# A change to a kernel

A Trainium2 kernel in Tile for eight cores. Each change is traced through the code before it is run; then its result is given, and at the end why.

## The inputs

From the reference program:

~~~python
D_MODEL = 1024
BATCH = 1
SEQ = 1024
DEPTH = 1
N_MIXERS = 2
N_HYENA_LAYERS = (DEPTH + N_MIXERS - 1) // N_MIXERS
N_NA_LAYERS = DEPTH // N_MIXERS
GRID_W = 64
RMS_EPS = 1e-6
HY_SHORT_CONV = 3
HY_EMB_DIM = 33
HY_N_BANDS = (HY_EMB_DIM - 1) // 2
HY_FILTER_WIDTH = 64
HY_FAST_DECAY_PCT = 0.3
HY_SLOW_DECAY_PCT = 1.5
HY_DECAY_TARGET = 1e-2
NA_HEADS = 16
NA_HEAD_DIM = D_MODEL // NA_HEADS
NA_KH = 8
NA_KW = 16
FFN_HIDDEN = -(-8 * D_MODEL // (3 * 256)) * 256
kernel_name = "hybrid_hyena_natten_encoder"
_drawn_inputs = setup_float32
def setup_float32(seed: int = 0) -> dict:
    key = jax.random.key(0)
    ks = iter(jax.random.split(key, 40))
    nrm = lambda shape, scale: scale * jax.random.normal(next(ks), shape, jnp.float32)
    D, F, NH, NN = D_MODEL, FFN_HIDDEN, N_HYENA_LAYERS, N_NA_LAYERS
    base_decay = jnp.abs(jnp.linspace(math.log(HY_DECAY_TARGET) / HY_SLOW_DECAY_PCT,
                                      math.log(HY_DECAY_TARGET) / HY_FAST_DECAY_PCT, D, dtype=jnp.float32))
    return {
        "x": nrm((BATCH, SEQ, D), 1.0),
        "norm_mix": 1.0 + nrm((DEPTH, D), 0.02),
        "norm_ffn": 1.0 + nrm((DEPTH, D), 0.02),
        "norm_final": 1.0 + nrm((D,), 0.02),
        "hy_w_in": nrm((NH, D, 3 * D), D ** -0.5),
        "hy_b_in": nrm((NH, 3 * D), 0.02),
        "hy_conv_w": nrm((NH, HY_SHORT_CONV, 3 * D), HY_SHORT_CONV ** -0.5),
        "hy_conv_b": nrm((NH, 3 * D), 0.02),
        "hy_f_w1": nrm((NH, HY_EMB_DIM, HY_FILTER_WIDTH), HY_EMB_DIM ** -0.5),
        "hy_f_b1": nrm((NH, HY_FILTER_WIDTH), 0.02),
        "hy_f_w2": nrm((NH, HY_FILTER_WIDTH, HY_FILTER_WIDTH), HY_FILTER_WIDTH ** -0.5),
        "hy_f_b2": nrm((NH, HY_FILTER_WIDTH), 0.02),
        "hy_f_w3": nrm((NH, HY_FILTER_WIDTH, HY_FILTER_WIDTH), HY_FILTER_WIDTH ** -0.5),
        "hy_f_b3": nrm((NH, HY_FILTER_WIDTH), 0.02),
        "hy_f_freq": 1.0 + nrm((NH, HY_FILTER_WIDTH), 0.02),
        "hy_f_wout": nrm((NH, HY_FILTER_WIDTH, 2 * D), HY_FILTER_WIDTH ** -0.5),
        "hy_decay": base_decay * (1.0 + nrm((NH, 2, D), 0.05)),
        "hy_skip": nrm((NH, D), 0.5),
        "hy_w_out": nrm((NH, D, D), D ** -0.5),
        "hy_b_out": nrm((NH, D), 0.02),
        "na_w_qkv": nrm((NN, D, 3 * D), D ** -0.5),
        "na_b_qkv": nrm((NN, 3 * D), 0.02),
        "na_rpb": nrm((NN, NA_HEADS, 2 * NA_KH - 1, 2 * NA_KW - 1), 0.02),
        "na_w_o": nrm((NN, D, D), D ** -0.5),
        "na_b_o": nrm((NN, D), 0.02),
        "ffn_w_gate": nrm((DEPTH, D, F), D ** -0.5),
        "ffn_w_up": nrm((DEPTH, D, F), D ** -0.5),
        "ffn_w_down": nrm((DEPTH, F, D), F ** -0.5),
    }
def setup_float32(seed=0):
    import zlib
    import numpy as np
    out = dict(_drawn_inputs(seed))
    spreads = {}
    factors = {'norm_mix': 3.148,
     'norm_ffn': 12.898,
     'norm_final': 8.961,
     'hy_b_in': 3.52,
     'hy_conv_b': 3.364,
     'hy_f_b1': 8.0,
     'hy_f_b2': 8.0,
     'hy_f_b3': 8.0,
     'hy_f_freq': 8.0,
     'hy_decay': 3.354,
     'hy_b_out': 22.552}
    for name, (base, spread) in spreads.items():
        noise = np.random.default_rng([zlib.crc32(name.encode()), seed]).standard_normal(out[name].shape)
        drawn = base * np.exp(spread * noise) if base else spread * noise
        out[name] = __import__('jax').numpy.asarray(drawn.astype(out[name].dtype))
    for name, factor in factors.items():
        out[name] = (out[name] * factor).astype(out[name].dtype)
    return out
def setup_inputs():
    return {k: jnp.asarray(v).astype(jnp.bfloat16) for k, v in setup_float32(0).items()}
~~~

## The kernel

This version passes the check below.

~~~python
import numpy as np
import ml_dtypes
from concourse import mybir
import concourse.bass as bass
from concourse.replica_groups import get_cc_xor_peer_info
BF = mybir.dt.bfloat16
F32 = mybir.dt.float32
ACT = mybir.ActivationFunctionType
ALU = mybir.AluOpType
EPS = 1e-6
ALL = [list(range(8))]
TWO_PI = 6.283185
MAGIC = 12582912.0
C8 = ("core_a", "core_b", "hbm")
NF = 6
SETS = ((0, 80), (80, 128))
GROUPS = ((0, 4), (4, 8))
def input_shard_spec():
    return {
        "hy_decay": (None, None, C8),
        "hy_skip": (None, C8),
        "ffn_w_gate": (None, None, "hbm"),
        "ffn_w_up": (None, None, "hbm"),
        "ffn_w_down": (None, "hbm", None),
    }
def _consts():
    bf = ml_dtypes.bfloat16
    n = np.arange(512)[:, None].astype(np.float64)
    j = np.arange(512)[None, :].astype(np.float64)
    th = np.pi * (2 * n + 1) * (4 * j + 1) / 4096.0
    mp = np.cos(th) + np.sin(th)
    mm = np.cos(th) - np.sin(th)
    perm = np.concatenate([np.arange(0, 512, 2), np.arange(1, 512, 2)])
    th1 = np.pi * (perm[:, None] + 1.0) * (4 * j + 1) / 2048.0
    cc, ss = np.cos(th1), np.sin(th1)
    def chunk(m):
        return m.reshape(4, 128, 512).transpose(1, 0, 2)
    fwd = np.stack([chunk(mp), chunk(mm)], axis=1)
    filt = np.stack([chunk(cc), chunk(ss)], axis=1)
    inv = np.stack([chunk(mp.T), chunk(mm.T)], axis=1)
    pos = np.concatenate([perm + 1, 1023 - perm])
    pos[1023] = 0
    L = 1024
    t = np.linspace(0.0, 1.0, L, dtype=np.float32).astype(np.float64)
    w = 2.0 * np.pi * np.arange(L) / L
    bands = np.linspace(1e-4, 15, 16)
    feat = np.concatenate([t[:, None], np.cos(bands[None] * w[:, None]), -np.sin(bands[None] * w[:, None])], axis=1)
    feat = feat[pos].T
    fe = np.zeros((97, 512), np.float32)
    fe[0:33] = feat[:, 0:512]
    fe[64:97] = feat[:, 512:1024]
    c0 = np.zeros((128, 80), np.float32)
    c0[:, 0:8] = -t[pos].reshape(8, 128).T
    p = np.arange(128)
    c0[:, 8] = np.where(p % 2 == 0, 1.0, -1.0)
    c0[:, 9] = -c0[:, 8]
    c0[:, 10] = EPS
    c0[:, 16:80] = np.eye(128).astype(bf).view(np.float32)
    return dict(
        fwd=np.ascontiguousarray(fwd).astype(bf),
        filt=np.ascontiguousarray(filt).astype(bf),
        inv=np.ascontiguousarray(inv).astype(bf),
        c0=c0,
        fe=fe,
    )
def kernel(tc, ins, outs):
    nc = tc.nc
    K = _consts()
    dr = {k: nc.inline_tensor(v, name="cst_" + k) for k, v in K.items()}
    out = outs[0]
    class Ordered:
        def __init__(self, eng):
            self.eng = eng
        def __getattr__(self, name):
            f = getattr(self.eng, name)
            return lambda *a, **k: tc.keep_in_program_order(f(*a, **k))
    vec, act, pool, pe = Ordered(nc.vector), Ordered(nc.scalar), Ordered(nc.gpsimd), Ordered(nc.tensor)
    sb = tc.alloc_tile_pool(name="sb", bufs=1)
    tmp = tc.alloc_tile_pool(name="tmp", bufs=2)
    psA = tc.alloc_tile_pool(name="psA", bufs=4, space=bass.MemoryType.PSUM)
    psB = tc.alloc_tile_pool(name="psB", bufs=1, space=bass.MemoryType.PSUM)
    psC = tc.alloc_tile_pool(name="psC", bufs=1, space=bass.MemoryType.PSUM)
    psE = tc.alloc_tile_pool(name="psE", bufs=1, space=bass.MemoryType.PSUM)
    psD = tc.alloc_tile_pool(name="psD", bufs=1, space=bass.MemoryType.PSUM)
    turn = [0]
    def bank(name, shape=(128, 512), dt=F32, pool=None):
        if pool is None:
            turn[0] += 1
            pool = (psA, psB, psA, psC, psA, psE, psA, psD)[turn[0] % 8]
        return pool.tile(list(shape), dt, tag="b", name=name)
    def bankB(name, shape=(128, 512), dt=F32):
        return bank(name, shape, dt, psB)
    share = {
        "y1": "hh", "x1T": "hh", "xr": "ha", "h2X": "E", "aT": "win", "prr": "sq0", "prs": "sq1", "PQ": "muk", "GR": "hm01",
        "prx": "hm01", "of": "muk", "x2g": "R1", "sq3": "R2", "x1g": "v", "sqT": "sq2", "sq3t": "s", "sq4": "v", "sq5": "x0g", "sq6": "R1", "sq7": "R2",
        "c0a": "rbc1", "c0b": "muk", "c0c": "ha", "wd0": "filt", "wd1": "fwd", "oall0": "xT0", "oall1": "xT1",
    }
    def T(shape, dt, name):
        return sb.tile(list(shape), dt, name=name, tag=share.get(name, name))
    def after(inst, *deps):
        for d in deps:
            tc.add_manual_dep(inst.ins, d.ins.name, mybir.DependencyInfo(mybir.DependencyClass.Sync, mybir.DependencyReason.DATA), reason="hold")
    def load(out_, in_, *deps):
        d = nc.sync.dma_start(out=out_, in_=in_)
        tc.keep_in_program_order(d)
        after(d, *deps)
        return d
    mm, tr = pe.matmul, pe.transpose
    act.preload_act_table(ACT.Exp)
    w1d = T([128, 64], BF, "w1d")
    vec.memset(w1d[:], 0.0)
    warm = T([128, 512], BF, "warm")
    vec.memset(warm[:], 1.0)
    rowsM = [T([1, 128], BF, "rowsM%d" % i) for i in range(4)]
    rowsG = T([8, 128], BF, "rowsG")
    w2d = T([128, 64], BF, "w2d")
    w3d = T([128, 64], BF, "w3d")
    rowsB = T([16, 128], BF, "rowsB")
    rowsL = T([24, 128], BF, "rowsL")
    wout2 = T([128, 2, 128], BF, "wout2")
    dec = T([128, 2, 128], BF, "dec")
    cI = T([128, 80], F32, "cI")
    feat = T([97, 512], F32, "feat")
    class SP:
        dma_start = staticmethod(lambda out, in_: load(out, in_))
    def rowm(eng, i):
        k = ("hy_f_freq", "hy_f_b1", "hy_f_b2", "hy_f_b3")[i]
        eng.dma_start(out=rowsM[i][:].rearrange("p (h c) -> p h c", h=2), in_=ins[k][0:1, :].unsqueeze(1).broadcast_to([1, 2, 64]))
    def stack(eng, w, k, n):
        for h in range(2):
            eng.dma_start(out=w[64 * h:64 * h + n, :], in_=ins[k][0])
    rowm(pool, 0)
    pool.dma_start(out=w1d[64:97, :], in_=ins["hy_f_w1"][0])
    pool.dma_start(out=w1d[0:33, :], in_=ins["hy_f_w1"][0])
    load(dec[:], ins["hy_decay"][0:1].broadcast_to([128, 2, 128]))
    act.dma_start(out=cI[:], in_=dr["c0"][:, :])
    act.dma_start(out=rowsG[:], in_=ins["norm_mix"].rearrange("o (c p) -> (o c) p", p=128))
    act.dma_start(out=feat[:], in_=dr["fe"][:, :])
    win = T([128, 8, 3, 128], BF, "win")
    wv = ins["hy_w_in"][0].rearrange("(k p) (g c) -> p k g c", p=128, g=3)
    xT = [T([128, 4, 1024], BF, "xT%d" % i) for i in range(2)]
    xv = ins["x"][0]
    xc = lambda c: xT[c // 4][:, c % 4, :]
    def loadx(i):
        tc.keep_in_program_order(nc.sync.dma_start_transpose(out=xT[i // 2][:, 2 * (i % 2):2 * (i % 2) + 2, :], in_=xv[:, 256 * i:256 * i + 256]))
    loadx(0)
    chp = bass.ds(nc.gpsimd.partition_id() * 128, 128)
    for k in range(8):
        pool.dma_start(out=win[:, k], in_=wv[:, k, :, chp])
    for h in range(2):
        pool.dma_start(out=wout2[64 * h:64 * h + 64], in_=ins["hy_f_wout"][0].rearrange("w (d c) -> w d c", d=2)[:, :, chp])
    rowm(SP, 1)
    rowm(SP, 2)
    rowm(SP, 3)
    stack(SP, w2d, "hy_f_w2", 64)
    loadx(1)
    stack(SP, w3d, "hy_f_w3", 64)
    pid = nc.sync.partition_id()
    offA = nc.s_assert_within(pid * 64 + (pid >> 2) * 512, 0, 960, skip_runtime_bounds_check_because="the core index is below 8, so the offset is at most 7 * 64 + 512")
    chA = bass.ds(offA, 64)
    chB = bass.ds(pid * 64 + 256, 64)
    loadx(2)
    loadx(3)
    ident = cI[:, 16:80].bitcast(BF)
    sgE = cI[:, 8:9]
    sgO = cI[:, 9:10]
    eps = cI[:, 10:11]
    def busy(n, pl=None):
        pb = bank("pb", pool=pl)
        for _ in range(n):
            mm(pb[:], lhsT=warm[:, 0:128], rhs=warm[:], start=True, stop=True)
    mask2 = T([128, 128], BF, "mask2")
    vec.memset(mask2[:], 0.0)
    vec.memset(mask2[0:64, 0:64], 1.0)
    vec.memset(mask2[64:128, 64:128], 1.0)
    ones = T([128, 1], BF, "ones")
    vec.memset(ones[:], 1.0)
    zero8 = T([128, 8], BF, "zero8")
    vec.memset(zero8[:], 0.0)
    mhalf = T([128, 8], F32, "mhalf")
    vec.memset(mhalf[:], -0.5)
    busy(8)
    dabs = T([128, 256], F32, "dabs")
    dec2 = dec[:].rearrange("p a b -> p (a b)")
    vec.scalar_tensor_tensor(out=dabs[:], in0=dec2, scalar=-1.0, in1=dec2, op0=ALU.mult, op1=ALU.max)
    E = T([128, 8, 256], BF, "E")
    for c in range(8):
        act.activation(out=E[:, c], in_=dabs[:], func=ACT.Exp, scale=cI[:, c:c + 1])
    act.preload_act_table(ACT.Silu)
    sq = [T([128, 1024], BF, "sq3t" if c == 3 else "sq%d" % c) for c in range(8)]
    def square(c):
        if c in (1, 5, 6):
            vec.tensor_tensor(out=sq[c][:], in0=xc(c), in1=xc(c), op=ALU.mult)
        else:
            act.activation(out=sq[c][:], in_=xc(c), func=ACT.Square)
    def pair(a, b, eng):
        eng.tensor_tensor(out=sq[a][:], in0=sq[a][:], in1=sq[b][:], op=ALU.add)
    filt = T([128, 2, 4, 512], BF, "filt")
    load(filt[:], dr["filt"][:, :, :, :])
    load(rowsL[0:8, :], ins["norm_ffn"].rearrange("o (c p) -> (o c) p", p=128))
    load(rowsL[8:16, :], ins["norm_final"].rearrange("(c p) -> c p", p=128))
    xO = T([128, 8, 128], BF, "xO")
    for i in range(2):
        load(xO[:, 4 * i:4 * i + 4, 0:64], xT[i][:, :, chA])
        load(xO[:, 4 * i:4 * i + 4, 64:128], xT[i][:, :, chB])
    fwd = T([128, 2, 4, 512], BF, "fwd")
    load(fwd[:], dr["fwd"][:, :, :, :])
    inv = T([128, 2, 4, 512], BF, "inv")
    load(inv[:], dr["inv"][:, :, :, :])
    wo = T([128, 8, 1024], BF, "wo")
    wov = ins["hy_w_out"][0].rearrange("(k p) d -> p k d", p=128)
    for i in range(2):
        load(wo[:, 4 * i:4 * i + 4], wov[:, 4 * i:4 * i + 4])
    wgv = ins["ffn_w_gate"][0].rearrange("(k p) f -> p k f", p=128)
    wuv = ins["ffn_w_up"][0].rearrange("(k p) f -> p k f", p=128)
    wdv = ins["ffn_w_down"][0].rearrange("(k p) d -> p k d", p=128)
    gu = []
    def load_gu(q, *deps):
        f0, f1 = 256 * q, min(256 * q + 256, 1408)
        t = T([128, 2, 8, f1 - f0], BF, "gu%d" % q)
        load(t[:, 0], wgv[:, :, f0:f1], *deps)
        load(t[:, 1], wuv[:, :, f0:f1], *deps)
        gu.append(t)
    load_gu(0)
    load_gu(1)
    load_gu(2)
    prF = bank("prF", (128, 128), pool=psC)
    mm(prF[:], lhsT=warm[0:1, 0:128], rhs=rowsM[0][:], start=True, stop=True)
    prG = bank("prG", (128, 8), BF, psE)
    tr(prG[:], rowsG[:], ident[0:8, 0:8])
    prM = bank("prM", (128, 4), pool=psD)
    for i in range(2):
        mm(prM[:, i:i + 1], lhsT=rowsM[i][:], rhs=warm[0:1, 0:1], start=True, stop=True)
    mfr = T([128, 2, 64], F32, "mfr")
    vec.scalar_tensor_tensor(out=mfr[:], in0=prF[:].rearrange("p (a b) -> p a b", a=2), scalar=1.0 / (2 * np.pi), in1=mask2[:].rearrange("p (a b) -> p a b", a=2), op0=ALU.mult, op1=ALU.mult)
    wf = []
    def wfold(w, p):
        t = T([p, 2, 64], F32, "wf%d" % len(wf))
        vec.tensor_tensor(out=t[:], in0=w[0:p].unsqueeze(1).broadcast_to([p, 2, 64]), in1=mfr[0:p], op=ALU.mult)
        wf.append(t)
    wfold(w1d, 97)
    s1 = T([128, 1], F32, "s1")
    vec.tensor_copy(out=s1[:], in_=prM[:, 0:1])
    sb2 = T([128, 3], F32, "sb2")
    s2 = T([128, 3], F32, "s2")
    def shifts(p, a, b):
        vec.tensor_scalar(out=sb2[:, a:b], in0=p, scalar1=s1[:], scalar2=None, op0=ALU.mult)
        vec.tensor_scalar(out=s2[:, a:b], in0=sb2[:, a:b], scalar1=1.0 / (2 * np.pi), scalar2=None, op0=ALU.mult)
        vec.tensor_scalar(out=sb2[:, a:b], in0=s2[:, a:b], scalar1=TWO_PI, scalar2=None, op0=ALU.mult)
    shifts(prM[:, 1:2], 0, 1)
    muk = T([128, 2, 512], F32, "muk")
    hm01 = T([128, 2, 512], F32, "hm01")
    h3 = T([128, 512], BF, "h3")
    hin = lambda l, c: feat[:, c] if l == 0 else hm01[:, l - 1, c]
    pm = {}
    def mlp_mm(l):
        pml = bankB("pm%d" % l, (128, 2, 256))
        for i in range(2):
            c = slice(256 * i, 256 * i + 256)
            pm[i] = pml[:, i, :]
            dt = mybir.dt.float32r if l == 2 else F32
            mm(pm[i], lhsT=wf[l][:].rearrange("p a b -> p (a b)").bitcast(dt), rhs=hin(l, c).bitcast(dt), start=True, stop=True)
    def mlp_act(l, halves=range(2), between=None):
        for i in halves:
            c = slice(256 * i, 256 * i + 256)
            u, k = muk[:, 0, c], muk[:, 1, c]
            vec.tensor_scalar(out=u, in0=pm[i], scalar1=s2[:, l:l + 1], scalar2=MAGIC, op0=ALU.add, op1=ALU.add)
            vec.scalar_tensor_tensor(out=k, in0=u, scalar=MAGIC, in1=pm[i], op0=ALU.subtract, op1=ALU.subtract)
            if i and between:
                between()
            act.activation(out=hm01[:, l, c] if l < 2 else h3[:, c], in_=k, func=ACT.Sin, scale=-TWO_PI, bias=sb2[:, l:l + 1])
    pz = {}
    def inproj(g, c0_, c1_, mix=(), n=0, hfs=range(2)):
        for hf in hfs:
            if c0_ == 0:
                pz[g, hf] = bank("pz%d%d" % (g, hf), pool=psA if g else (psD, psC)[hf])
            for c in range(c0_, c1_):
                mm(pz[g, hf][:], lhsT=win[:, c, g, :], rhs=xc(c)[:, 512 * hf:512 * hf + 512], start=(c == 0), stop=(c == 7))
                for _ in range(n):
                    if mix:
                        mix.pop(0)()
    g1c = T([128, 8], BF, "g1c")
    def gain(g, eng, a):
        eng.tensor_tensor(out=win[:, a:a + 2, g, :], in0=win[:, a:a + 2, g, :], in1=g1c[:, a:a + 2].unsqueeze(2).broadcast_to([128, 2, 128]), op=ALU.mult)
    def gains(a):
        for g in (2, 1, 0):
            gain(g, pool, a)
    ms1 = T([128, 8], F32, "ms1")
    CS = (0, 1, 3, 5, 4)
    def stats():
        pst = bank("pst", (128, 40), pool=psE)
        one = lambda c, b: lambda: mm(pst[:, b:b + 1], lhsT=sq[c][:, 128 * b:128 * b + 128], rhs=ones[:], start=False, stop=(c == CS[-1] and b == 7))
        return pst, [lambda: mm(pst[:, 0:8], lhsT=warm[:, 0:128], rhs=zero8[:], start=True, stop=False)] + [one(c, b) for c in CS for b in range(8)]
    def evict_z(g, z, hfs=range(2)):
        for hf in hfs:
            vec.tensor_tensor(out=z[:, 1 + 512 * hf:513 + 512 * hf], in0=pz[g, hf][:], in1=rbc1[:, 512 * hf:512 * hf + 512], op=ALU.mult)
    def conv(g, z):
        pc = []
        for hf in range(2):
            p = bank("pc%d%d" % (g, hf), pool=psA)
            for k in range(3):
                mm(p[:], lhsT=dg[g, k][:], rhs=z[:, 512 * hf + k:512 * hf + k + 512], start=(k == 0), stop=(k == 2))
            pc.append(p)
        return pc
    v = T([128, 1024], BF, "v")
    s = T([128, 1024], BF, "s")
    x0g = T([128, 1024], BF, "x0g")
    hh = T([128, 8, 256], BF, "hh")
    ha = T([128, 8, 256], BF, "ha")
    rbc1 = T([128, 1024], F32, "rbc1")
    rs1h = T([128, 8], BF, "rs1h")
    vec.tensor_copy(out=g1c[:], in_=prG[:])
    mlp_mm(0)
    busy(2, psA)
    gain(2, vec, 0)
    gain(1, vec, 0)
    mlp_act(0, (0,))
    gain(0, vec, 0)
    mlp_act(0, (1,))
    gains(2)
    square(0)
    square(2)
    gains(4)
    pool.dma_start(out=rowsB[0:9, :], in_=ins["hy_conv_w"].rearrange("o k (g c) -> (o k g) c", g=3)[:, chp])
    pool.dma_start(out=rowsB[9:12, :], in_=ins["hy_b_in"].rearrange("o (g c) -> (o g) c", g=3)[:, chp])
    pool.dma_start(out=rowsB[12:15, :], in_=ins["hy_conv_b"].rearrange("o (g c) -> (o g) c", g=3)[:, chp])
    pool.dma_start(out=rowsB[15:16, :], in_=ins["hy_skip"][:, :])
    pool.dma_start(out=rowsL[16:24, :], in_=ins["hy_b_out"].rearrange("o (c p) -> (o c) p", p=128))
    gains(6)
    inproj(2, 0, 2)
    inproj(1, 0, 2)
    wfold(w2d, 128)
    square(1)
    inproj(0, 0, 2)
    prN = bank("prN", (128, 2), pool=psE)
    for i in range(2):
        mm(prN[:, i:i + 1], lhsT=rowsM[i + 2][:], rhs=warm[0:1, 0:1], start=True, stop=True)
    shifts(prN[:], 1, 3)
    mlp_mm(1)
    mlp_act(1)
    wfold(w3d, 128)
    square(3)
    inproj(2, 2, 4)
    inproj(1, 2, 4)
    inproj(0, 2, 4, hfs=(0,))
    mlp_mm(2)
    pair(0, 2, vec)
    mlp_act(2, between=lambda: square(4))
    square(7)
    square(5)
    square(6)
    inproj(0, 2, 4, hfs=(1,))
    dg = {}
    def diag(g):
        for k in range(3):
            dg[g, k] = T([128, 128], BF, "dg%d%d" % (g, k))
            pool.tensor_scalar(out=dg[g, k][:], in0=ident, scalar1=colsB[:, 3 * k + g:3 * k + g + 1], scalar2=0.0, op0=ALU.mult, op1=ALU.add)
    def tap(q, pl=psB):
        ph = bank("ph%d" % q, (128, 2, 256), pool=pl)
        for i in range(2):
            c = 2 * q + i
            b0 = 64 * (c // 4)
            mm(ph[:, i, :], lhsT=h3[b0:b0 + 64, 128 * (c % 4):128 * (c % 4) + 128],
               rhs=wout2[b0:b0 + 64].rearrange("p a b -> p (a b)"), start=True, stop=True)
        vec.tensor_tensor(out=hh[:, 2 * q:2 * q + 2, :], in0=ph[:], in1=E[:, 2 * q:2 * q + 2, :], op=ALU.mult)
        act.activation(out=ha[:, 2 * q:2 * q + 2], in_=hh[:, 2 * q:2 * q + 2], func=ACT.Abs)
    pst, mix = stats()
    inproj(2, 4, 6, mix, 3)
    inproj(1, 4, 6, mix, 3, hfs=(0,))
    tap(0)
    pair(5, 6, vec)
    pair(4, 7, vec)
    inproj(1, 4, 6, mix, 3, hfs=(1,))
    tap(2)
    inproj(0, 4, 6, mix, 5)
    vec.tensor_scalar(out=ms1[:], in0=pst[:, 0:8], scalar1=1.0 / 1024.0, scalar2=EPS, op0=ALU.mult, op1=ALU.add)
    with nc.allow_low_precision(reason="operand of a bf16 matmul"):
        for hf in range(2):
            pool.tensor_tensor(out=rs1h[:, 4 * hf:4 * hf + 4], in0=ms1[:, 4 * hf:4 * hf + 4], in1=mhalf[:, 0:4], op=ALU.pow)
    tap(1)
    inproj(2, 6, 8)
    mm(pst[:, 8:9], lhsT=wout2[64:128, 0, :], rhs=h3[64:128, 511:512], start=True, stop=True)
    h00 = T([128, 1], F32, "h00")
    vec.tensor_copy(out=h00[:], in_=pst[:, 8:9])
    vec.memset(h3[64:128, 511:512], 0.0)
    inproj(1, 6, 8, hfs=(0,))
    prb1 = {}
    def rbcast(hf):
        prb1[hf] = bank("prb1%d" % hf, (128, 4, 128), pool=psB)
        for b in range(4):
            mm(prb1[hf][:, b, :], lhsT=rs1h[:, 4 * hf + b:4 * hf + b + 1].broadcast_to([128, 128]), rhs=ident, start=True, stop=True)
        act.copy(out=rbc1[:, 512 * hf:512 * hf + 512], in_=prb1[hf][:].rearrange("p a b -> p (a b)"))
    rbcast(0)
    prB = pst[:, 12:20].bitcast(BF)
    prL = pst[:, 20:32].bitcast(BF)
    tr(prB, rowsB[:], ident[0:16, 0:16])
    tr(prL, rowsL[:], ident[0:24, 0:24])
    colsB = T([128, 16], F32, "colsB")
    vec.tensor_copy(out=colsB[:], in_=prB)
    colsL = T([128, 24], F32, "colsL")
    g2c, gfc, boc = colsL[:, 0:8], colsL[:, 8:16], colsL[:, 16:24]
    vec.tensor_copy(out=colsL[:], in_=prL)
    zt = [T([128, 1026], BF, "zt%d" % i) for i in range(3)]
    for g in range(3):
        vec.tensor_scalar(out=zt[g][:, 0:1026:1025], in0=colsB[:, 9 + g:10 + g].broadcast_to([128, 2]), scalar1=-1.0, scalar2=None, op0=ALU.mult)
    cbias = T([128, 3], F32, "cbias")
    vec.tensor_tensor(out=cbias[:], in0=colsB[:, 0:3], in1=colsB[:, 3:6], op=ALU.add)
    vec.tensor_tensor(out=cbias[:], in0=cbias[:], in1=colsB[:, 6:9], op=ALU.add)
    vec.tensor_tensor(out=cbias[:], in0=cbias[:], in1=colsB[:, 9:12], op=ALU.mult)
    vec.tensor_tensor(out=cbias[:], in0=cbias[:], in1=colsB[:, 12:15], op=ALU.add)
    diag(2)
    diag(1)
    identN = T([128, 128], BF, "identN")
    pool.tensor_scalar(out=identN[:], in0=ident, scalar1=-1.0, scalar2=0.0, op0=ALU.mult, op1=ALU.add)
    inproj(1, 6, 8, hfs=(1,))
    rbcast(1)
    evict_z(2, zt[2])
    tap(3, psE)
    inproj(0, 6, 8)
    h00a = T([128, 1], F32, "h00a")
    act.activation(out=h00a[:], in_=h00[:], func=ACT.Abs)
    evict_z(1, zt[1])
    RC = T([128, 4, 2, 128], BF, "RC")
    RS = T([128, 4, 2, 128], BF, "RS")
    h0 = hh[:, :, 0:128]
    h1 = hh[:, :, 128:256]
    vec.tensor_tensor(out=RC[:, :, 0, :], in0=h0[:, 0:4], in1=h1[:, 0:4], op=ALU.add)
    pool.tensor_tensor(out=RS[:, :, 1, :], in0=h0[:, 0:4], in1=h1[:, 0:4], op=ALU.subtract)
    pool.tensor_tensor(out=RS[:, :, 0, :], in0=h0[:, 4:8], in1=h1[:, 4:8], op=ALU.add)
    vec.tensor_tensor(out=RC[:, :, 1, :], in0=h0[:, 4:8], in1=h1[:, 4:8], op=ALU.subtract)
    pc = conv(2, zt[2])
    for hf in range(2):
        act.activation(out=v[:, 512 * hf:512 * hf + 512], in_=pc[hf][:], func=ACT.Identity, bias=cbias[:, 2:3])
    psum_s = bankB("ps_s", (128, 1))
    for c in range(8):
        for d in range(2):
            mm(psum_s[:], lhsT=ha[:, c, 128 * d:128 * d + 128], rhs=ones[:], start=(c == 0 and d == 0), stop=(c == 7 and d == 1))
    ssum = T([128, 1], F32, "ssum")
    vec.tensor_tensor(out=ssum[:], in0=psum_s[:], in1=h00a[:], op=ALU.add)
    evict_z(0, zt[0], (0,))
    ginv = T([128, 1], F32, "ginv")
    vec.reciprocal(out=ginv[:], in_=ssum[:])
    vec.tensor_scalar(out=ginv[:], in0=ginv[:], scalar1=1.0 / 2048.0, scalar2=None, op0=ALU.mult)
    evict_z(0, zt[0], (1,))
    dcol = T([128, 1], F32, "dcol")
    vec.scalar_tensor_tensor(out=dcol[:], in0=colsB[:, 15:16], scalar=ssum[:], in1=h00[:], op0=ALU.mult, op1=ALU.add)
    Dk = T([128, 128], BF, "Dk")
    vec.tensor_scalar(out=Dk[:], in0=ident, scalar1=dcol[:], scalar2=None, op0=ALU.mult)
    pc = conv(1, zt[1])
    vec.scalar_tensor_tensor(out=s[:, 0:512], in0=pc[0][:], scalar=cbias[:, 1:2], in1=v[:, 0:512], op0=ALU.add, op1=ALU.mult)
    vec.scalar_tensor_tensor(out=s[:, 1023:511:-1], in0=pc[1][:], scalar=cbias[:, 1:2], in1=v[:, 512:1024], op0=ALU.add, op1=ALU.mult)
    yrecv = [T([128, 8, 64], BF, "yrecv%d" % i) for i in range(2)]
    h2X = T([128, 2, 8, 128], BF, "h2X")
    prr = T([128, 8, 128], BF, "prr")
    oall = [T([128, 4, 1024], BF, "oall%d" % i) for i in range(2)]
    GR = T([128, 4, 2, 2, 128], BF, "GR")
    def spectrum(jc):
        js = slice(128 * jc, 128 * jc + 128)
        pg = bank("pg%d" % jc, (128, 2, 2, 128), pool=(psB, psE, None, None)[jc])
        for par in range(2):
            for c in (2 * par, 2 * par + 1):
                mm(pg[:, par], lhsT=filt[:, 0, c, js], rhs=RC[:, c], start=(c == 2 * par), stop=False)
            for c in (2 * par, 2 * par + 1):
                mm(pg[:, par], lhsT=filt[:, 1, c, js], rhs=RS[:, c], start=False, stop=(par == 0 and c == 1))
        mm(pg[:, 1, 0, :], lhsT=warm[:, 0:128], rhs=Dk[:], start=False, stop=True)
        od = tmp.tile([128, 2, 128], F32, tag="od", name="od")
        act.copy(out=od[:], in_=pg[:, 1])
        vec.tensor_tensor(out=GR[:, jc, :, 0, :], in0=pg[:, 0], in1=od[:], op=ALU.add)
        vec.tensor_tensor(out=GR[:, jc, 0, 1, :], in0=od[:, 0], in1=pg[:, 0, 0], op=ALU.subtract)
        vec.tensor_tensor(out=GR[:, jc, 1, 1, :], in0=pg[:, 0, 1], in1=od[:, 1], op=ALU.subtract)
    c0a = T([128, 1024], F32, "c0a")
    c0b = T([128, 1024], F32, "c0b")
    c0c = T([128, 1024], F32, "c0c")
    z0 = zt[0]
    wg = T([128, 4], F32, "wg")
    pool.tensor_scalar(out=wg[:, 0:3], in0=colsB[:, 0:9:3], scalar1=ginv[:], scalar2=None, op0=ALU.mult)
    pool.tensor_scalar(out=wg[:, 3:4], in0=cbias[:, 0:1], scalar1=ginv[:], scalar2=None, op0=ALU.mult)
    pool.tensor_scalar(out=c0a[:], in0=z0[:, 0:1024], scalar1=wg[:, 0:1], scalar2=wg[:, 3:4], op0=ALU.mult, op1=ALU.add)
    pool.tensor_scalar(out=c0b[:], in0=z0[:, 1:1025], scalar1=wg[:, 1:2], scalar2=0.0, op0=ALU.mult, op1=ALU.add)
    pool.tensor_scalar(out=c0c[:], in0=z0[:, 2:1026], scalar1=wg[:, 2:3], scalar2=0.0, op0=ALU.mult, op1=ALU.add)
    pool.tensor_tensor(out=c0a[:], in0=c0a[:], in1=c0b[:], op=ALU.add)
    pool.tensor_tensor(out=x0g[:, 0:512], in0=c0a[:, 0:512], in1=c0c[:, 0:512], op=ALU.add)
    spectrum(0)
    spectrum(1)
    psP = bank("psP", (128, 4, 128), pool=psA)
    psM = bank("psM", (128, 4, 128), pool=psA)
    for p, idn in ((psP, ident), (psM, identN)):
        for c in range(4):
            mm(p[:, c, :], lhsT=s[:, 128 * c:128 * c + 128], rhs=ident, start=True, stop=False)
            mm(p[:, c, :], lhsT=s[:, 512 + 128 * c:640 + 128 * c], rhs=idn[:], start=False, stop=True)
    R1 = T([128, 4, 2, 128], BF, "R1")
    R2 = T([128, 4, 2, 128], BF, "R2")
    vec.tensor_copy(out=R1[:, :, 0, :], in_=psP[:])
    act.activation(out=R1[:, :, 1, :], in_=psM[:], func=ACT.Copy, scale=sgE)
    vec.tensor_copy(out=R2[:, :, 0, :], in_=psM[:])
    act.activation(out=R2[:, :, 1, :], in_=psP[:], func=ACT.Copy, scale=sgO)
    PQ = T([128, 4, 2, 256], BF, "PQ")
    def forward(jc):
        pp = bank("pp%d" % jc, (128, 2, 256))
        for q, R in enumerate((R1, R2)):
            for c in range(4):
                mm(pp[:, q, :], lhsT=fwd[:, q, c, 128 * jc:128 * jc + 128], rhs=R[:, c].rearrange("p a b -> p (a b)"), start=(c == 0), stop=(c == 3))
        return lambda: act.copy(out=PQ[:, jc], in_=pp[:])
    U = T([128, 4, 3, 128], BF, "U")
    V = T([128, 4, 3, 128], BF, "V")
    def product(jc):
        P, Q = PQ[:, jc, 0, :], PQ[:, jc, 1, :]
        Gr = GR[:, jc, 0].rearrange("p a b -> p (a b)")
        Gn = GR[:, jc, 1].rearrange("p a b -> p (a b)")
        t1, t2, t3, t4 = (tmp.tile([128, 256], BF, tag="t%d" % k, name="t%d" % k) for k in range(1, 5))
        pool.tensor_tensor(out=t4[:], in0=P, in1=Gn, op=ALU.mult)
        vec.tensor_tensor(out=t1[:], in0=P, in1=Gr, op=ALU.mult)
        vec.tensor_tensor(out=t2[:], in0=Q, in1=Gn, op=ALU.mult)
        vec.tensor_tensor(out=t3[:], in0=Q, in1=Gr, op=ALU.mult)
        vec.tensor_tensor(out=U[:, jc, 0:2, :].rearrange("p a b -> p (a b)"), in0=t1[:], in1=t2[:], op=ALU.add)
        vec.tensor_tensor(out=V[:, jc, 0:2, :].rearrange("p a b -> p (a b)"), in0=t3[:], in1=t4[:], op=ALU.subtract)
    def negate(W, jc):
        act.activation(out=W[:, jc, 2, :], in_=W[:, jc, 1, :], func=ACT.Copy, scale=-1.0)
    for jc in range(2, 4):
        spectrum(jc)
    copies = [forward(jc) for jc in range(4)]
    copies[0]()
    copies[1]()
    product(0)
    negate(U, 0)
    copies[2]()
    negate(V, 0)
    product(1)
    negate(U, 1)
    copies[3]()
    negate(V, 1)
    product(2)
    negate(U, 2)
    negate(V, 2)
    product(3)
    negate(U, 3)
    vec.tensor_scalar(out=V[:, 3, 2, :], in0=V[:, 3, 1, :], scalar1=-1.0, scalar2=None, op0=ALU.mult)
    pool.tensor_tensor(out=x0g[:, 1023:511:-1], in0=c0a[:, 512:1024], in1=c0c[:, 512:1024], op=ALU.add)
    ym = [bank("ym%d" % i, (128, 256)) for i in range(2)]
    yp = [bank("yp%d" % i, (128, 256)) for i in range(2)]
    def inv_u0(i, jc):
        a, b = 256 * i, 256 * i + 256
        mm(yp[i][:], lhsT=U[:, jc, 0, :], rhs=inv[:, 0, jc, a:b], start=(jc == 0), stop=False)
    def inv_u(i, jc):
        a, b = 256 * i, 256 * i + 256
        if (i, jc) != (1, 0):
            inv_u0(i, jc)
        mm(ym[i][:, 0::2], lhsT=U[:, jc, 1, :], rhs=inv[:, 0, jc, a:b:2], start=(jc == 0), stop=False)
        if jc < 3:
            mm(ym[i][:, 1::2], lhsT=U[:, jc, 2, :], rhs=inv[:, 0, jc, a + 1:b:2], start=False, stop=False)
    def inv_vm(i, jc):
        a, b = 256 * i, 256 * i + 256
        mm(ym[i][:], lhsT=V[:, jc, 0, :], rhs=inv[:, 1, jc, a:b], start=False, stop=False)
        if jc == 3:
            mm(ym[i][:, 1::2], lhsT=U[:, jc, 2, :], rhs=inv[:, 0, jc, a + 1:b:2], start=False, stop=True)
    def inv_vp(i, jc):
        a, b = 256 * i, 256 * i + 256
        mm(yp[i][:, 1::2], lhsT=V[:, jc, 1, :], rhs=inv[:, 1, jc, a + 1:b:2], start=False, stop=False)
        mm(yp[i][:, 0::2], lhsT=V[:, jc, 2, :], rhs=inv[:, 1, jc, a:b:2], start=False, stop=(jc == 3))
    em = T([128, 512], F32, "em")
    for i, jc in ((0, 0), (0, 1), (0, 2), (0, 3), (1, 0), (1, 1), (1, 2), (1, 3)):
        inv_u(i, jc)
        if (i, jc) == (0, 3):
            inv_u0(1, 0)
        inv_vm(i, jc)
        if jc == 3:
            act.copy(out=em[:, 256 * i:256 * i + 256], in_=ym[i][:])
        inv_vp(i, jc)
    busy(2)
    ysend = [T([128, 8, 64], BF, "ysend%d" % i) for i in range(2)]
    yt = T([128, 1024], BF, "yt")
    for i in range(2):
        a, b = 256 * i, 256 * i + 256
        ys = ysend[i][:].rearrange("p s f -> p (s f)")
        vec.tensor_tensor(out=yt[:, a:b], in0=yp[i][:], in1=em[:, a:b], op=ALU.add)
        vec.tensor_tensor(out=yt[:, 512 + a:512 + b], in0=yp[i][:], in1=em[:, a:b], op=ALU.subtract)
        vec.tensor_tensor(out=ys[:, 0:256], in0=yt[:, a:b], in1=x0g[:, a:b], op=ALU.mult)
        ylast = vec.tensor_tensor(out=ys[:, 511:255:-1], in0=yt[:, 512 + a:512 + b], in1=x0g[:, 512 + a:512 + b], op=ALU.mult)
    load_gu(3, ylast)
    load_gu(4, ylast)
    with tc.collective(replica_groups=ALL, shared_outs=[yrecv[0][:], yrecv[1][:], h2X[:], prr[:], oall[0][:], oall[1][:]], sems=13, alternate_barrier_sems=True) as cc:
        def pair_send(dst, src, sem):
            for arm in tc.SwitchCoreId([mybir.EngineType.Pool], n=128):
                i = get_cc_xor_peer_info(arm.logical, 1, node_id_4=arm.node_id_4)
                cc.remote_dma(dst, src, remote_sem=sem, pid=i.peer_pid, routing_id=i.peer_routing_id, dma_engine_mask=i.peer_dma_mask)
            cc.wait_inc(sem, 16, acquire=[dst])
        incs = [cc.remote_dma_broadcast_einops(yrecv[i][:], ysend[i][:], remote_sem=cc.sems[8 * i], rearrange="R p S f -> S p R f") for i in range(2)]
        for i in range(2):
            cc.wait_inc(cc.sems[8 * i], incs[i], acquire=[yrecv[i][:]])
        x1T = T([128, 8, 128], F32, "x1T")
        x1g = T([128, 8, 128], BF, "x1g")
        sqT = T([128, 8, 128], BF, "sqT")
        pms = bank("pms", (128, 1))
        for i in range(2):
            ts = slice(64 * i, 64 * i + 64)
            for dc in range(8):
                pw = bank("pw%d%d" % (i, dc), (128, 64))
                for r in range(8):
                    mm(pw[:], lhsT=wo[:, r, 128 * dc:128 * dc + 128], rhs=yrecv[i][:, r, :], start=(r == 0), stop=(r == 7))
                vec.scalar_tensor_tensor(out=x1T[:, dc, ts], in0=pw[:], scalar=boc[:, dc:dc + 1], in1=xO[:, dc, ts], op0=ALU.add, op1=ALU.add)
                act.activation(out=x1g[:, dc, ts], in_=x1T[:, dc, ts], func=ACT.Copy, scale=g2c[:, dc:dc + 1])
                if dc % 2:
                    pool.tensor_tensor(out=sqT[:, dc - 1:dc + 1, ts], in0=x1T[:, dc - 1:dc + 1, ts], in1=x1T[:, dc - 1:dc + 1, ts], op=ALU.mult)
        aT = T([128, 11, 2, 128], BF, "aT")
        rbc = T([128, 128], BF, "rbc")
        def gate_up_mm(hc, rhs, n, ks=range(8), pf=None):
            w = gu[hc // 2]
            i = hc % 2
            if pf is None:
                pf = bank("pf", (128, 2, n))
            for k in ks:
                for m in range(2):
                    mm(pf[:, m, :], lhsT=w[:, m, k, 128 * i:128 * i + 128], rhs=rhs(k), start=(k == 0 and m == 0), stop=(k == 7 and m == 1))
            return pf
        def gate_up_ev(pf, n, rb, dst):
            g_, u_ = pf[:, 0, :], pf[:, 1, :]
            if rb:
                gt = tmp.tile([128, 2, 128], F32, tag="gt", name="gt")
                vec.tensor_tensor(out=gt[:], in0=pf[:], in1=rbc[:].unsqueeze(1).broadcast_to([128, 2, 128]), op=ALU.mult)
                g_, u_ = gt[:, 0, :], gt[:, 1, :]
            sl = tmp.tile([128, 256], BF, tag="sl", name="sl")
            act.activation(out=sl[:, 0:n], in_=g_, func=ACT.Silu)
            vec.tensor_tensor(out=dst, in0=u_, in1=sl[:, 0:n], op=ALU.mult)
        own = lambda k: x1g[:, k, :]
        pf0 = gate_up_mm(0, own, 128, range(6))
        pf1 = gate_up_mm(1, own, 128, range(6))
        gate_up_mm(0, own, 128, range(6, 8), pf0)
        for dc in range(8):
            mm(pms[:], lhsT=sqT[:, dc, :], rhs=ones[:], start=(dc == 0), stop=(dc == 7))
        ms2 = T([128, 1], F32, "ms2")
        vec.tensor_scalar(out=ms2[:], in0=pms[:], scalar1=1.0 / 1024.0, scalar2=EPS, op0=ALU.mult, op1=ALU.add)
        rs2h = T([128, 1], BF, "rs2h")
        with nc.allow_low_precision(reason="operand of a bf16 matmul"):
            pool.tensor_tensor(out=rs2h[:], in0=ms2[:], in1=mhalf[:, 0:1], op=ALU.pow)
        gate_up_mm(1, own, 128, range(6, 8), pf1)
        pf2 = gate_up_mm(2, own, 128, range(4))
        prb = bank("prb", (128, 128))
        mm(prb[:], lhsT=rs2h[:].broadcast_to([128, 128]), rhs=ident, start=True, stop=True)
        act.copy(out=rbc[:], in_=prb[:])
        gate_up_mm(2, own, 128, range(4, 8), pf2)
        for i in range(2):
            h2i = vec.tensor_tensor(out=h2X[:, 0, 4 * i:4 * i + 4, :], in0=x1g[:, 4 * i:4 * i + 4, :], in1=rbc[:].unsqueeze(1).broadcast_to([128, 4, 128]), op=ALU.mult)
        pair_send(h2X[:, 1], h2X[:, 0], cc.sems[1])
        load_gu(5, h2i)
        wd = [T([128, n, 1024], BF, "wd%d" % i) for i, n in enumerate((4, 4, 3))]
        for i, n in enumerate((4, 4, 3)):
            load(wd[i][:], wdv[:, 4 * i:4 * i + n], h2i)
        gate_up_ev(pf0, 128, True, aT[:, 0, 0, :])
        gate_up_ev(pf1, 128, True, aT[:, 1, 0, :])
        gate_up_ev(pf2, 128, True, aT[:, 2, 0, :])
        for hc in range(3, NF):
            gate_up_ev(gate_up_mm(hc, own, 128), 128, True, aT[:, hc, 0, :])
        for hc in range(NF, 11):
            gate_up_ev(gate_up_mm(hc, lambda k: h2X[:, :, k, :], 256), 256, False, aT[:, hc].rearrange("p a b -> p (a b)"))
        for hc in range(NF):
            gate_up_ev(gate_up_mm(hc, lambda k: h2X[:, 1, k, :], 128), 128, False, aT[:, hc, 1, :])
        prs = T([128, 8, 128], BF, "prs")
        order = list(range(NF, 11)) + list(range(NF))
        def down(p, d0, d1, side, t0, t1, a=0, b=11):
            for d in range(d0, d1):
                for n in range(a, b):
                    hc = order[n]
                    mm(p[:, d - d0, :], lhsT=wd[hc // 4][:, hc % 4, 128 * d:128 * d + 128], rhs=aT[:, hc, side, t0:t1], start=(n == 0 and d == d0), stop=(n == 10 and d == d1 - 1 and side == 1))
        def flat(x, t):
            t0, t1 = SETS[t]
            return x[:].rearrange("p a b -> p (a b)")[:, 8 * t0:8 * t1].rearrange("p (a b) -> p a b", a=8)
        def partner(t, i):
            t0, t1 = SETS[t]
            cs = slice(4 * i, 4 * i + 4)
            pd = bank("pd%d%d" % (t, i), (128, 4, t1 - t0))
            down(pd, 4 * i, 4 * i + 4, 1, t0, t1, 0, 8)
            down(pd, 4 * i, 4 * i + 4, 1, t0, t1, 8, 11)
            act.copy(out=flat(prs, t)[:, cs], in_=pd[:])
        x2g = T([128, 8, 128], BF, "x2g")
        sq3 = T([128, 8, 128], BF, "sq3")
        of = T([80, 2, 1024], BF, "of")
        ovL = out[0][0:256].rearrange("(r t) d -> t r d", t=64)
        ovH = out[0][768:1024].rearrange("(r t) d -> t r d", t=64)
        ovM = out[0][256:768].rearrange("(r t) d -> t r d", t=64)
        po = {}
        prx = T([128, 8, 128], BF, "prx")
        def rows_mm(t, i):
            t0, t1 = SETS[t]
            d0, d1 = GROUPS[i]
            p = po[t, i] = bank("po%d%d" % (t, i), (128, d1 - d0, t1 - t0))
            down(p, d0, d1, 0, t0, t1)
        def rows_add(t, i):
            t0, t1 = SETS[t]
            d0, d1 = GROUPS[i]
            for d in range(d0, d1):
                mm(po[t, i][:, d - d0, :], lhsT=ident, rhs=flat(prx, t)[:, d, :], start=False, stop=(d == d1 - 1))
        def rows_res(t):
            t0, t1 = SETS[t]
            vec.tensor_tensor(out=flat(prx, t), in0=flat(prr, t), in1=x1T[:, :, t0:t1], op=ALU.add)
        def rows_ev(t, i):
            t0, t1 = SETS[t]
            d0, d1 = GROUPS[i]
            cs = slice(d0, d1)
            act.activation(out=sq3[:, cs, t0:t1], in_=po[t, i][:], func=ACT.Square, scale=1.0 / 32.0)
            vec.tensor_tensor(out=x2g[:, cs, t0:t1], in0=po[t, i][:], in1=gfc[:, cs].unsqueeze(2).broadcast_to([128, d1 - d0, t1 - t0]), op=ALU.mult)
        def rows_out(t):
            t0, t1 = SETS[t]
            n = t1 - t0
            pm3 = bank("pm3%d" % t, (n, 1))
            for dc in range(8):
                mm(pm3[:], lhsT=sq3[:, dc, t0:t1], rhs=ones[:], start=(dc == 0), stop=(dc == 7))
            ms3 = T([n, 1], F32, "ms3%d" % t)
            act.activation(out=ms3[:], in_=pm3[:], func=ACT.Sqrt, bias=eps[0:n])
            rs3 = T([n, 1], F32, "rs3%d" % t)
            vec.reciprocal(out=rs3[:], in_=ms3[:])
            o = of[0:n, t, :]
            for i in range(2):
                pt3 = bank("pt3%d%d" % (t, i), (n, 4, 128), BF)
                for d in range(4):
                    tr(pt3[:, d, :], x2g[:, 4 * i + d, t0:t1], ident)
                src = pt3[:].rearrange("p a b -> p (a b)")
                if i == 0:
                    vec.tensor_scalar(out=o[:, 0:512], in0=src, scalar1=rs3[:], scalar2=None, op0=ALU.mult)
                else:
                    act.activation(out=o[:, 512:1024], in_=src, func=ACT.Copy, scale=rs3[:])
        PIECES = (((4, slice(0, 512)), (11, slice(512, 1024))), ((6, slice(0, 512)), (9, slice(512, 1024))))
        def send(part, fin):
            for arm in tc.SwitchCoreId([mybir.EngineType.Pool], n=128):
                rank = arm.logical % 8
                if fin is not None and rank:
                    t0, t1 = SETS[fin]
                    p = get_cc_xor_peer_info(arm.logical, rank, node_id_4=arm.node_id_4)
                    for sem, cs in PIECES[fin]:
                        cc.remote_dma(oall[rank // 4][t0:t1, rank % 4, cs], of[0:t1 - t0, fin, cs], remote_sem=cc.sems[sem + rank // 4], pid=p.peer_pid, routing_id=p.peer_routing_id, dma_engine_mask=p.peer_dma_mask)
                if part is not None:
                    p = get_cc_xor_peer_info(arm.logical, 1, node_id_4=arm.node_id_4)
                    cc.remote_dma(flat(prr, part), flat(prs, part), remote_sem=cc.sems[2 + part], pid=p.peer_pid, routing_id=p.peer_routing_id, dma_engine_mask=p.peer_dma_mask)
                    cc.wait_inc(cc.sems[2 + part], 16, acquire=[flat(prr, part)])
                if fin is not None and not rank:
                    t0, t1 = SETS[fin]
                    for sem, cs in PIECES[fin]:
                        cc.wait_inc(cc.sems[sem], 48, acquire=[oall[0][t0:t1, :, cs]])
                        cc.wait_inc(cc.sems[sem + 1], 32, acquire=[oall[1][t0:t1, :, cs]])
        def store(t, *deps):
            t0, t1 = SETS[t]
            m = max(t0, 64)
            for arm in tc.SwitchCoreId([mybir.EngineType.SP], n=128):
                if arm.logical % 8 == 0:
                    if t0 < 64:
                        load(ovL[:, 0, :], of[0:64, t, :], *deps)
                    load(ovM[m - 64:t1 - 64, 0, :], of[m - t0:t1 - t0, t, :], *deps)
                    for _, cs in PIECES[t]:
                        if t0 < 64:
                            load(ovL[:, 1:4, cs], oall[0][0:64, 1:4, cs])
                        load(ovM[m - 64:t1 - 64, 1:4, cs], oall[0][m:t1, 1:4, cs])
                        if t0 < 64:
                            load(ovH[:, :, cs], oall[1][0:64, :, cs])
                        load(ovM[m - 64:t1 - 64, 4:8, cs], oall[1][m:t1, :, cs])
        act.preload_act_table(ACT.Sqrt)
        partner(0, 0)
        partner(0, 1)
        send(0, None)
        rows_mm(0, 0)
        rows_res(0)
        rows_mm(0, 1)
        for i in range(2):
            rows_add(0, i)
            rows_ev(0, i)
        partner(1, 0)
        rows_out(0)
        partner(1, 1)
        send(1, 0)
        rows_mm(1, 0)
        rows_mm(1, 1)
        rows_res(1)
        store(0)
        for i in range(2):
            rows_add(1, i)
            rows_ev(1, i)
        rows_out(1)
        send(None, 1)
        store(1)
    psD.release()
    psE.release()
    psC.release()
    psB.release()
    psA.release()
    tmp.release()
    sb.release()
~~~

## The check

Each version is built for the chip and then run in the instruction-level simulator with its race detector on. The run must end, and the outputs must be finite and agree with the reference within bounds. A version can fail by a data race, a semaphore race, a deadlock, NaN or inf, wrong values, a read of memory that it has not written, or a refusal by the build. The simulator fills memory that was never written with NaN and refuses most reads of bytes that still belong to an earlier tile. Tile gives a tile its slot at its first write; tiles of one tag take their slots in the order in which the code first writes them, while other ready work may be reordered; a deadlock over slots is found when the kernel is built.

## Change 1, to the kernel above

~~~diff
--- before.py
+++ after.py
@@ -557,14 +557,11 @@
         a, b = 256 * i, 256 * i + 256
         mm(yp[i][:, 1::2], lhsT=V[:, jc, 1, :], rhs=inv[:, 1, jc, a + 1:b:2], start=False, stop=False)
         mm(yp[i][:, 0::2], lhsT=V[:, jc, 2, :], rhs=inv[:, 1, jc, a:b:2], start=False, stop=(jc == 3))
-    em = T([128, 512], F32, "em")
     for i, jc in ((0, 0), (0, 1), (0, 2), (0, 3), (1, 0), (1, 1), (1, 2), (1, 3)):
-        inv_u(i, jc)
         if (i, jc) == (0, 3):
             inv_u0(1, 0)
+        inv_u(i, jc)
         inv_vm(i, jc)
-        if jc == 3:
-            act.copy(out=em[:, 256 * i:256 * i + 256], in_=ym[i][:])
         inv_vp(i, jc)
     busy(2)
     ysend = [T([128, 8, 64], BF, "ysend%d" % i) for i in range(2)]
@@ -572,8 +569,8 @@
     for i in range(2):
         a, b = 256 * i, 256 * i + 256
         ys = ysend[i][:].rearrange("p s f -> p (s f)")
-        vec.tensor_tensor(out=yt[:, a:b], in0=yp[i][:], in1=em[:, a:b], op=ALU.add)
-        vec.tensor_tensor(out=yt[:, 512 + a:512 + b], in0=yp[i][:], in1=em[:, a:b], op=ALU.subtract)
+        vec.tensor_tensor(out=yt[:, a:b], in0=yp[i][:], in1=ym[i][:], op=ALU.add)
+        vec.tensor_tensor(out=yt[:, 512 + a:512 + b], in0=yp[i][:], in1=ym[i][:], op=ALU.subtract)
         vec.tensor_tensor(out=ys[:, 0:256], in0=yt[:, a:b], in1=x0g[:, a:b], op=ALU.mult)
         ylast = vec.tensor_tensor(out=ys[:, 511:255:-1], in0=yt[:, 512 + a:512 + b], in1=x0g[:, 512 + a:512 + b], op=ALU.mult)
     load_gu(3, ylast)
~~~

### Trace

1. The diff in order.
   - Hunk 1a drops the tile `em`, [128, 512] fp32 in SBUF, tag "em".
   - Hunk 1b moves `inv_u0(1, 0)` in front of `inv_u(0, 3)`. It touches the PSUM tiles `yp[1]` and `yp[0]`/`ym[0]`.
   - Hunk 1c drops the two ScalarE copies `act.copy(out=em[...], in_=ym[i][:])`.
   - Hunk 2 makes the two `vec.tensor_tensor` ops on `yt` read `in1=ym[i][:]` in place of `em[:, a:b]`. The shapes are unchanged, [128, 256].

2. Is the name `em` still read anywhere? Its only reads were the two `in1=em[:, a:b]` operands, and both are replaced. The map `share` gives no other tile the tag "em", so no tile takes or waits on that slot. 2 KiB per partition is freed.

3. Does the moved `inv_u0` break a group? For (0,0), (0,1) and (0,2), `inv_u(0, jc)` writes `yp[0]` and `ym[0]`. At (0,3) the new order is the `yp[1]` matmul with `start=(jc == 0)`, which is True, and then `inv_u0(0, 3)` into `yp[0]` with start False. `yp[1]` is [128, 256] fp32, 1 KiB padded to one bank, and is a different live tile from `yp[0]`. The clear of the written bits therefore stays in the bank of `yp[1]`. The groups of `yp[0]` and `ym[0]` keep their bits.

4. The later trip (1,0): `if (i, jc) != (1, 0)` skips a second start for `yp[1]`. Then `ym[1][:, 0::2]` starts with True and `ym[1][:, 1::2]` runs with False on cleared columns, so it overwrites. `inv_vm(1, 0)` adds across all 256 columns, and `inv_vp(1, 0)` adds into `yp[1]`, whose bits are set. At (1,3) the stops come in `inv_vm` and `inv_vp`, as before. Each `yp[1]` sum has the same terms. The reorder is harmless.

5. Does the longer life of `ym[0]` and `ym[1]` close a cycle over slots? Four consecutive `bank` calls for ym/yp take turns in the eight-long rotation: two use slots of `psA` (four bufs), two use single pools. `pb` from `busy(2)` is the fifth. If a later tile needs a slot that `ym` holds, TensorE waits for the VectorE reads. Those reads need only `yp[i]`, `ym[i]`, `x0g` and `yt`, all produced by work ahead of `busy(2)`. No cycle forms.

6. Could the reads of `ym[i]` race TensorE? The tiles differ in bank from the tiles being written by later matmuls, and the reads depend on the matmuls that write `ym[i]` and `yp[i]`. Those semaphores come from the tile history. The removed ScalarE copies also remove the only ScalarE reader of those banks, so no pair of engines is left unordered.

7. Are the new operands legal? `vec.tensor_tensor(out=yt[:, a:b], in0=yp[i][:], in1=ym[i][:], op=ALU.add)` has `in0` from `yp = [bank("yp%d" % i, ...)]` and `in1` from `ym = [bank("ym%d" % i, ...)]`. All pools that `bank` chooses carry `space=bass.MemoryType.PSUM`. Both tensor inputs therefore lie in PSUM. Before the change `in1` was an SBUF copy. The Trainium skill (PSUM) states that a VectorE instruction may take at most one tensor input from PSUM, and that the silicon reads the second as zeros without an error. Neither exception it gives, pointer scalars and the match-value pairs, fits a plain `tensor_tensor`.

8. The same form occurs in the subtract, and for i = 0 and 1, so four instructions break the rule on every schedule. With zeros for the second input, `yt[:, a:b]` and `yt[:, 512+a:512+b]` would both become `yp[i]`. The odd part of the inverse transform would be lost and all of `ysend` would be wrong. The neighbouring code holds to the limit: `spectrum` copies `pg[:, 1]` to `od` before combining it with `pg[:, 0]`.

9. Weighing: the reorder, the slots and the ordering close. The double PSUM input is certain and static, visible from operand spaces alone, so a builder check of operand rules would meet it before any run. Were it let through, wrong finite values would follow if the simulator models the zeros. The forecast is a refusal at build, with wrong values as the second choice.

Verdict before the run: the build refuses it (chance of passing: 7 in 100).

### Result

The version was refused by the build.

~~~text
AssertionError: tensor_tensor: in0 and in1 cannot both be in PSUM; an instruction reads at most one non-scalar input from PSUM (copy one to SBUF first)
~~~

## Trying a fix

Steps 7 and 8 found this fault: the message's `in0` and `in1` are `yp[i]` and `ym[i]` in the `yt` add and subtract. One operand must reach SBUF. Copying `yp[i]` keeps the new `in1=ym[i][:]` reads and leaves `em` dropped.

~~~diff
--- before.py
+++ after.py
@@ -570,6 +570,8 @@
         a, b = 256 * i, 256 * i + 256
         ys = ysend[i][:].rearrange("p s f -> p (s f)")
-        vec.tensor_tensor(out=yt[:, a:b], in0=yp[i][:], in1=ym[i][:], op=ALU.add)
-        vec.tensor_tensor(out=yt[:, 512 + a:512 + b], in0=yp[i][:], in1=ym[i][:], op=ALU.subtract)
+        ye = tmp.tile([128, 256], F32, tag="od", name="ye")
+        act.copy(out=ye[:], in_=yp[i][:])
+        vec.tensor_tensor(out=yt[:, a:b], in0=ye[:], in1=ym[i][:], op=ALU.add)
+        vec.tensor_tensor(out=yt[:, 512 + a:512 + b], in0=ye[:], in1=ym[i][:], op=ALU.subtract)
         vec.tensor_tensor(out=ys[:, 0:256], in0=yt[:, a:b], in1=x0g[:, a:b], op=ALU.mult)
         ylast = vec.tensor_tensor(out=ys[:, 511:255:-1], in0=yt[:, 512 + a:512 + b], in1=x0g[:, 512 + a:512 + b], op=ALU.mult)
~~~

Each `tensor_tensor` now has one PSUM input, and the fp32 copy changes no value. `ye` needs 1 KiB per partition, the size of `od`, and takes one of the two existing slots after the `spectrum` reads, so SBUF does not grow. `ym[1]` stays in `psB` until the VectorE reads, and those wait only on earlier work. A slot cycle or a second hidden fault is unlikely. Chance of passing: 93 in 100.

The patched version was refused by the build.

~~~text
[INTERNAL_ERROR] [NCC_INLA001] Unhandled exception with message: === BIR verification failed ===
Reason: Instruction output is consumed by FP32r matmult I-344 but is not rounded to FP32r
Instruction: I-273
Opcode: Activation
Instruction Source: (Activation: I-273)Source Kernel "test_kernel:timed_kernel"File "kernel.py",line 76
~~~

### A second try, on top of the first

The run no longer reports the first fault; the verifier, reached now, reports another. It says that an Activation output, I-273, feeds FP32r matmul I-344 unrounded. Line 76 is likely the wrapper lambda in `Ordered`, so it names no call. The code has one FP32r use: `mlp_mm(2)` bitcasts `wf[2]` and `hm01[:, 1, c]` to `float32r`. The code has one FP32r use aside, `mlp_act(1)` writes that `hm01` half by a Sin activation declared F32, and `wfold(w3d, 128)` writes `wf[2]` as F32. Neither line belongs to change 1, and the kernel before it passed with both; the message does not show why the verdict differs. A repair can make the consumer read fp32. This, as in `mlp_mm(0)` and `mlp_mm(1)`, covers both operands in one line and rounds nothing.

~~~diff
--- before.py
+++ after.py
@@ -259,5 +259,5 @@
             c = slice(256 * i, 256 * i + 256)
             pm[i] = pml[:, i, :]
-            dt = mybir.dt.float32r if l == 2 else F32
+            dt = F32
             mm(pm[i], lhsT=wf[l][:].rearrange("p a b -> p (a b)").bitcast(dt), rhs=hin(l, c).bitcast(dt), start=True, stop=True)
     def mlp_act(l, halves=range(2), between=None):
~~~

With `dt = F32` no matmul in the kernel has an FP32r operand, so the quoted rule has no consumer to test, whichever Activation I-273 is. The fp32 form already serves `l` 0 and 1 with the same shapes, and the values lose no precision. No tile, bank or semaphore is added. The risk is that the verifier stopped at its first finding and another follows, since the reason for its changed verdict is not shown. Chance of passing: 84 in 100.

The patched version passed the check.

The last run confirms that the two changes together satisfy both messages and give right values; the patched version was not run on a chip. It cures the faults for the check. It gives up FP32r in `mlp_mm(2)` and restores two ScalarE copies, now of `yp[i]`. The message does not say which call made I-273, but the only FP32r matmuls are those of `mlp_mm(2)`. "with the same shapes" is false: `wf[0]` has 97 partitions, not 128.

## Why change 1 failed

The rule that decides the first refusal stands in the build's message and on the Trainium skill's PSUM page: a VectorE instruction takes at most one non-scalar input from PSUM. Before change 1, the ScalarE copies into the SBUF tile `em` kept the add and the subtract within it.

The second refusal rests on another rule, as the message puts it: an instruction output, here that of an Activation, that is consumed by an FP32r matmul has to be rounded to FP32r. The printed code breaks it at `mlp_mm(2)`, whose operands are written as F32 and only bitcast. The kernel before change 1 holds the same lines and passed, so the runs do not show why the verifier objected only later. With `dt = F32` no such matmul is left.

On a chip. The build refuses this version, so no program exists and nothing reaches a chip.

The trace in hindsight. The forecast was right: the build refused the version. Step 7 decided it, and step 8 counted four instructions correctly. Step 5 contains a false statement: it lists "`x0g` and `yt`, all produced by work ahead of `busy(2)`". `yt` is created after `busy(2)` and is the output of those very instructions, not something they wait for. Its finding about slots does not depend on this. Step 6 says too much when it calls the removed copies "the only ScalarE reader of those banks" and sets the banks of `ym[i]` apart from those of later matmuls. That holds for the tiles `ym[i]`, not for the banks: `ym[1]` lies in the one bank of `psB`, from which ScalarE also reads `prb1` and `pg0`, and a later `pw` tile is written there. The order in that bank comes from the tile history and from the release of the slot, so the finding of step 6 stands. The first refusal settles the doubt in step 9 whether the builder checks the rule.

The patched version keeps `inv_u0(1, 0)` ahead of `inv_u(0, 3)` and still reads `ym[i]` directly after `busy(2)`. Its pass supports steps 3 and 4 on the groups and step 5 on the longer life of the `ym` banks. The trace did not look at the FP32r operands, which change 1 does not touch.

To carry over. When a change removes a copy out of PSUM and lets the consumer read the bank directly, check the memory space of every tensor input of that VectorE instruction, since at most one may lie in PSUM.
